# A change to a kernel

A Trainium2 kernel in raw Bass. Each change is traced through the code before it is run; then its result is given, and at the end why.

## The inputs

From the reference program:

~~~python
D_MODEL = 1024
BATCH = 1
SEQ = 256
DEPTH = 1
DEC_BATCH = 1
DEC_SEQ = 1024
PAST_LEN = 512
GRID_W = 64
HEAD_DIM = 64
ATTN_SCALE = HEAD_DIM ** -0.5
EPS = 1e-6
NA_HEADS = 8
NA_WIDTH = NA_HEADS * HEAD_DIM
NA_KH = 8
NA_KW = 16
NA_QCB = 16
NA_KCB = 32
NA_NCB = GRID_W // NA_QCB
WA_Q_HEADS = 8
WA_KV_HEADS = 2
WA_GROUP = WA_Q_HEADS // WA_KV_HEADS
WA_WIDTH = WA_Q_HEADS * HEAD_DIM
WA_KV_WIDTH = WA_KV_HEADS * HEAD_DIM
WINDOW = 128
WA_BLOCK = 128
ROPE_HALF = HEAD_DIM // 2
ROPE_BASE = 10000.0
IN_SPLITS = (NA_WIDTH, NA_WIDTH, NA_WIDTH, NA_WIDTH,
             WA_WIDTH, WA_KV_WIDTH, WA_KV_WIDTH, WA_WIDTH,
             D_MODEL, D_MODEL)
D_IN = 4 * NA_WIDTH + 2 * WA_WIDTH + 2 * WA_KV_WIDTH + 2 * D_MODEL
kernel_name = "hybrid_natten_swa_diffusion_step"
_drawn_inputs = setup_inputs
def setup_inputs(seed: int = 0) -> dict:
    key = jax.random.key(seed)
    ks = jax.random.split(key, 20)
    f32 = jnp.float32
    nrm = lambda k, shp, s: jax.random.normal(k, shp, f32) * s
    return {
        "x_prompt": nrm(ks[0], (BATCH, SEQ, D_MODEL), 1.0),
        "x_sample": nrm(ks[1], (DEC_BATCH, DEC_SEQ, D_MODEL), 1.0),
        "cache_a_k": nrm(ks[2], (DEC_BATCH, DEPTH, PAST_LEN, NA_HEADS, HEAD_DIM), 1.0),
        "cache_a_v": nrm(ks[3], (DEC_BATCH, DEPTH, PAST_LEN, NA_HEADS, HEAD_DIM), 1.0),
        "cache_b_k": nrm(ks[4], (DEC_BATCH, DEPTH, PAST_LEN, WA_KV_HEADS, HEAD_DIM), 1.0),
        "cache_b_v": nrm(ks[5], (DEC_BATCH, DEPTH, PAST_LEN, WA_KV_HEADS, HEAD_DIM), 1.0),
        "c": nrm(ks[6], (DEC_BATCH, D_MODEL), 1.0),
        "c_ctx": nrm(ks[7], (D_MODEL,), 1.0),
        "w_ada": nrm(ks[8], (DEPTH, D_MODEL, 3 * D_MODEL), D_MODEL ** -0.5),
        "b_ada": nrm(ks[9], (DEPTH, 3 * D_MODEL), 0.02),
        "w_in": nrm(ks[10], (DEPTH, D_MODEL, D_IN), D_MODEL ** -0.5),
        "rpb_a": nrm(ks[11], (DEPTH, NA_HEADS, 2 * NA_KH - 1, 2 * NA_KW - 1), 0.1),
        "sink_b": nrm(ks[12], (DEPTH, WA_Q_HEADS), 0.5),
        "w_br_a": nrm(ks[13], (DEPTH, NA_WIDTH, D_MODEL), NA_WIDTH ** -0.5),
        "w_br_b": nrm(ks[14], (DEPTH, WA_WIDTH, D_MODEL), WA_WIDTH ** -0.5),
        "w_out": nrm(ks[15], (DEPTH, D_MODEL, D_MODEL), D_MODEL ** -0.5),
        "final_norm_g": 1.0 + nrm(ks[16], (D_MODEL,), 0.02),
    }
def setup_inputs(seed=0):
    import zlib
    import numpy as np
    out = dict(_drawn_inputs(seed))
    spreads = {}
    factors = {'cache_a_k': 3.364,
     'cache_a_v': 3.015,
     'cache_b_k': 3.808,
     'cache_b_v': 3.406,
     'rpb_a': 64.0,
     'sink_b': 28.856,
     'final_norm_g': 8.197}
    for name, (base, spread) in spreads.items():
        noise = np.random.default_rng([zlib.crc32(name.encode()), seed]).standard_normal(out[name].shape)
        drawn = base * np.exp(spread * noise) if base else spread * noise
        out[name] = __import__('jax').numpy.asarray(drawn.astype(out[name].dtype))
    for name, factor in factors.items():
        out[name] = (out[name] * factor).astype(out[name].dtype)
    return out
~~~

## The kernel

This version passes the check below. Parts that the changes do not touch are left out, as marked.

~~~python
from contextlib import ExitStack
import numpy as np
import concourse.bass as bass
from concourse import mybir
F32 = mybir.dt.float32
F32R = mybir.dt.float32r
F16 = mybir.dt.float16
UP = 32768.0
HALF_UP = 16384.0
SUM_DOWN = 2.0 ** -24
SQUARE_DOWN = 2.0 ** -16
LEAST = 1e-13
# ... lines 13 to 18 left out
LAT, PROMPT = 1024, 256
TOK = LAT + PROMPT
# ... lines 21 to 33 left out
PAIRS = 4
EPS = 1e-6
QSCALE = -(HD ** -0.5)
KEY_SCALE = HD ** -0.5
BIG = 1e30
VH = 10
GROUPS = [(0, 512), (512, 512), (1024, 256)]
GATE_BLOCKS = 24
GPP = 3
UNITS9 = [(b, t0, n) for b in range(3) for t0, n in ((0, 428), (428, 426), (854, 426))]
UNITS10 = [(0, 0, 512), (0, 512, 384), (0, 896, 384), (1, 0, 384), (1, 384, 384), (1, 768, 512),
           (2, 0, 384), (2, 384, 384), (2, 768, 256), (2, 1024, 256)]
UNITS = [UNITS9] * (PAIRS - 1) + [UNITS10] * (PAIRS + 1)
UNIT0 = [sum(len(u) for u in UNITS[:p]) for p in range(2 * PAIRS + 1)]
ENDS = [[max(i for i, u in enumerate(units) if u[0] == b) + 1 for b in range(3)] for units in UNITS]
STEPS = 9
SAMPLES = STEPS - 1
NT = 7
SILU_BLOCKS = 8
def is_silu(p, u):
    return p * GPP + UNITS[p][u][0] < SILU_BLOCKS
def silus(units):
    every = [is_silu(p, u) for p in range(2 * PAIRS) for u in range(len(UNITS[p]))]
    return sum(every[:units])
# ... lines 58 to 66 stand in the diff
            mm = eng.matmul(out, lhs(a, k), rhs(b, k), start=(k == 0 and i == 0), stop=(k == n_k - 1 and i == 2))
    return mm
def front(nc, io, block, left, right, right_later, ident, scol, hm, hm_raw, wv, wkb, wt, wraw, craw, w_in, w_hi, w_lo, most):
    def sem(name):
        return nc.alloc_semaphore(name=name)
    cbs, modf, ss, rms, rstd, epsc = (left[n] for n in ("cbs", "modf", "ss", "rms", "rstd", "epsc"))
    ccol, bcol = cbs[:, 0:2 * KD].rearrange("p (k s) -> p k s", s=2), cbs[:, 2 * KD:4 * KD]
    x1, x2, h32, pick, pick_r = left["x1"], left["x2"], left["h32"], left["pick"], left["pick_r"]
    wada, x0 = right["wada"], right["x0"]
    cos, sin, raw, swp, rot = (right_later[n] for n in ("cos", "sin", "raw", "swp", "rot"))
    kst, vst, vout, kout, gw = (right_later[n] for n in ("kst", "vst", "vout", "kout", "gw"))
    mod_ps, t_ps, k_ps, v_ps = (right_later[n] for n in ("mod_ps", "t_ps", "k_ps", "v_ps"))
    junk = left["junk"]
    spare = vout[:, :, :].rearrange("p a b -> p (a b)")
    sel = cbs[:, 4 * KD:4 * KD + 2]
    rows = [hm_raw[:, 1, k, 832:1088] for k in range(KD)]
    cpad = hm_raw[:, 1, :, 1088:1120]
    gacc = x1[:, 2:4, :]
    gacc_hi, gacc_lo = right_later["gacc_hi"], wt[:, 1, :, :]
    grow = sin[0:2, :]
    brow = [raw[0:2, :], swp[0:2, :]]
    XG = [(0, 4), (4, 4), (8, 2)]
    NX = len(XG)
    PROMPT_G = NX - 1
    CHUNK = [(g, k) for g in range(NX) for k in range(KD)]
    TT = TOK // P
# ... lines 93 to 266 left out
    def _(pe):
# ... lines 268 to 291 left out
        def first_values(k, tiles):
            pe.wait_ge(lo_done, k + 1)
            pe.wait_ge(wv_lo, k // 2 + 1)
            for t in tiles:
# ... lines 296 to 382 left out
    def _(act):
        def square(g, t):
# ... lines 385 to 388 left out
            to = x1[:, t, :] if g == 0 else spare[:, 0:D] if (g, t) == (1, 2) else junk[:, :]
# ... lines 390 to 630 left out
        for u in range(16, 19):
            value(u)
            cached_max(u - 16)
        dve.wait_ge(table_in, 64)
        dve.wait_ge(g_mm, 1)
        for c in range(2):
            dve.tensor_tensor(grow[:, c * 512:(c + 1) * 512], t_ps[0:2, c, :], brow[c], ALU.add).then_inc(g_row, 1)
        value(19)
    return [(v_out[i], 16 * 2 * TT // 4) for i in range(4)] + [(out_done, 224), (v_max, 2 * TT + 3)], (v_hi, v_max)
SWAP16 = [(i + 16) % 32 for i in range(32)]
def pairs(nc, io, block, hm, ident, wt, wraw, craw, w_in, w_hi, w_lo, tiles, own, counts, earlier_stage, branch, earlier_sums=None, f=None):
    A = branch == "a"
    def sem(name):
        return nc.alloc_semaphore(name=f"{name}_{branch}")
    q1, q2, kk, kc, ost, otmp = (tiles[n] for n in ("q1", "q2", "kk", "kc", "ost", "otmp"))
    pr = [tiles["pr"], tiles["pr2"]]
    gst = craw[:, :].rearrange("p (u c) -> p u c", u=2)
    mn, nm, mx, den, rden = (tiles[n] for n in ("mn", "nm", "mx", "den", "rden"))
    sink, nsink, nsk, esk, den2 = (tiles[n] for n in ("sink", "nsink", "nsk", "esk", "den2"))
    s_ps, o_ps, d_ps = (tiles[n] for n in ("s_ps", "o_ps", "d_ps"))
    g_ps = o_ps[:, 1, :]
    f_ps = o_ps[:, 1, 2 * P:4 * P]
    pre, mx3, half_raw = tiles["pre"], tiles["mx3"], tiles["half"]
    PRE, SCALED, FACTORS = 32, 7, 12
# ... lines 655 to 661 stand in the diff
    VB = TOK // P
    vraw, v16, vc16 = (own[n] for n in ("vraw", "v16", "vc16"))
    if A:
        comb = own["comb"]
        kout = otmp[:, 0:PROMPT]
    else:
        band, raw, swp, cos, sin = (own[n] for n in ("band", "raw", "swp", "cos", "sin"))
        rot = tiles["rot_b"]
# ... lines 670 to 676 stand in the diff
    else:
        SPLITS = [(2, 0, 0), (3, 0, 2), (0, 1, 5), (1, 1, STEPS)]
        READY = [BEFORE - 1, BEFORE, BEFORE + 1, BEFORE + 2]
    LAST_AT = {2: 4, 3: 6}
    NG = PROJ * 3
    if A:
        PROJECTED = [(0, 0, 0), (0, 1, 1), (0, 2, 2), (1, 2, 3), (1, 0, 1), (1, 1, 3)]
    else:
        PROJECTED = [(0, 2, 0), (0, 0, 1), (0, 1, 3)]
    O_STORES = 1 if A else 2
    EARLY = 5 if A else 2
    TURNED = 2
    CACHE_AT = 1
    UNITS_AHEAD = 0 if A else 1
    BEHIND = 0 if A else 1
    PROMPT_AT = 5 if A else 1
    VALUES_AT = 3
    PROMPT_READY = 4 if A else 1
    GATED_AT = [1, 3, 5, 7]
    def tile(i, part, k):
        return wt[:, SLOT[i], part, k * P:(k + 1) * P]
    def ready(p, i):
        return p * TILES + READY[i]
    (craw_in, c_split, ckh, cvh, s_done, m_done, exp_done, r_done, ph_done, pl_done, v1_done, v_split, scale,
     pv_done, ot_done, o_done, d_done, g_done, proj_done, xa, xd, m1_done, den_done) = (counts[n] for n in COUNTS)
    g_out = [counts["g_out0"], counts["g_out1"]]
    xh_in, xl_in = [counts["xh_in0"], counts["xh_in1"]], [counts["xl_in0"], counts["xl_in1"]]
    v_in, o_out, x_used = sem("v_in"), sem("o_out"), sem("x_used")
    proj0, x0, m10 = (0, 0, 0) if A else (PAIRS * 6, PAIRS * 9, PAIRS * SAMPLES)
    if A:
        comb_in = [sem("comb_in0"), sem("comb_in1")]
        tanh_done = sem("tanh_done")
        ko_done, ko_out, q2_zero = (sem(n) for n in ("ko_done", "ko_out", "q2_zero"))
        stored, (v_hi, v_max) = earlier_stage
    else:
        tanh_done = None
        const_in, m3_done, esk_done = (sem(n) for n in ("const_in", "m3_done", "esk_done"))
        r_raw, r_swp, r_cos, r_sin, r_rot, nsk_done = (
            sem(n) for n in ("r_raw", "r_swp", "r_cos", "r_sin", "r_rot", "nsk_done"))
        o_out_a, ko_out_a = earlier_stage
    sink_in, kk_in = counts["sink_in"], [counts["kk_in0"], counts["kk_in1"]]
# ... lines 718 to 723 stand in the diff
    def grid(ap, r0, nr, c0, ncol):
        return ap[..., 0:LAT].rearrange("p (r c) -> p r c", c=GRID_W)[:, r0:r0 + nr, c0:c0 + ncol]
    def rows(ap, g):
        return ap.rearrange("p (r j c) -> p r j c", r=HALF_ROWS, c=CW) if A and g < 2 else ap
    def by_column(ap, g):
        if g == 2 or not A:
            return ap[..., GROUPS[g][0]:GROUPS[g][0] + GROUPS[g][1]]
        return ap[..., 0:LAT].rearrange("p (j r c) -> p r j c", r=ROWS, c=CW)[:, g * HALF_ROWS:(g + 1) * HALF_ROWS]
    def tile_of(s, t):
        return 2 * ((s - 1) % 4) + t if A else s - 1
    def near0(s, t):
        return max(tile_of(s, t) - 1, 0)
    def near_n(s, t):
        return min(tile_of(s, t) + 2, BLOCKS) - near0(s, t)
    def near_bank(s, t):
        return s_ps[:, 2 * t + 1, 0:near_n(s, t) * P]
    def blocks_of(s, t):
        return 4 if s == 0 else 4 + near_n(s, t)
    def scores_run(s, t):
        return s_ps[:, 2 * t:2 * t + 2, :].rearrange("p a b -> p (a b)")[:, 0:blocks_of(s, t) * P]
    def probs(n):
        return pr[n % 2]
    def probs_run(s, t, n):
# ... lines 747 to 817 left out
    def add_halves(dve, p, s):
# ... lines 819 to 825 left out
        if s == 0:
            for h in range(2):
                c = slice(2 * h * P, 2 * (h + 1) * P)
                last = dve.tensor_tensor(ost[HD * h:HD * h + HD, LAT:TOK], bank[0:HD, c], otmp[0:HD, c], ALU.add)
# ... lines 830 to 842 left out
    def _(sp):
# ... lines 844 to 849 left out
        def body(p, last):
            pb = p + base
            def load_tile(n):
                i, ahead, _ = SPLITS[n]
# ... lines 854 to 862 left out
                sp.wait_ge(w_lo, p * TILES + BEFORE + n)
                sp.dma_start(wraw[:, :], src).then_inc(w_in, 16)
            def load_half(hh):
                m, h = hh // 2, hh % 2
                src = io["w_br"][m] if m < KD else io["w_out"][:, m - KD, :]
                if hh > 0:
                    sp.wait_ge(sq_sum, SQUARED.index(("w", hh - 1)) + 1)
                sp.dma_start(half_raw[:, :], src[:, h * 512:(h + 1) * 512]).then_inc(pre_in, 16)
            def load_caches():
                for slot in range(2):
                    sp.wait_ge(g_out[slot], in_slot(slot, UNIT0[pb]) * 16)
                read = [i for i, e in enumerate(SQUARED) if e[0] == "g" and e[1] < silus(UNIT0[pb])]
                if read:
                    sp.wait_ge(sq_sum, read[-1] + 1)
                sp.dma_start(craw[:, 0:PAST], io["ck" + branch][p]).then_inc(craw_in, 16)
                sp.dma_start(craw[:, PAST:PAST + 4 * CH * HD], io["cv" + branch][p]).then_inc(craw_in, 16)
            def load_bias(h):
                sp.wait_ge(m_done, pb * 2 * STEPS)
                sp.dma_start(comb[:, h, :], io["bias"][2 * p + h]).then_inc(comb_in[h], 16)
            def load_values():
                if not fresh(p):
                    return
                if loads(p) > 0:
                    sp.wait_ge(v_split, loads(p))
                if A:
                    v = io["v_d"][0:LAT, :].rearrange("(r j c) n -> j r c n", r=ROWS, j=CB)
                    for j in range(CB):
                        sp.dma_start(vraw[:, j, :], v[j, :, :, p * P:(p + 1) * P]).then_inc(v_in, 16)
                    sp.dma_start(vraw[:, CB:VB, :], io["v_d"][LAT:TOK, p * P:(p + 1) * P].rearrange("(t p) n -> p t n", p=P)
                                 ).then_inc(v_in, 16)
                    return
                sp.wait_ge(pv_done, PAIRS * STEPS)
                c0 = NA_HEADS * HD + kv * HD
                sp.dma_start(vraw[:, :, :], io["v_d"][:, c0:c0 + HD].rearrange("(t p) n -> p t n", p=P)).then_inc(v_in, 16)
            kv = 0 if A else p // 2
            def load_keys(kv, h, c0, c1, done):
                sp.dma_start(kk[:, h, c0:c1].bitcast(F32), io["kb_d"][kv, h:h + 2, :, c0:c1].rearrange("a d t -> (a d) t")
                             ).then_inc(done, 16)
# ... lines 901 to 906 stand in the diff
                load_bias(0)
                load_bias(1)
            load_values()
            if last:
                for slot in range(2):
                    sp.wait_ge(g_out[slot], in_slot(slot, UNIT0[pb]) * 16)
                sp.wait_ge(o_out_a, PAIRS * 16)
                load_gt(sp, f, io, 0, 0)
                load_gt(sp, f, io, 0, 1)
                load_first_gate(sp, f, io, 0)
                load_first_sums(sp, f, io, 0)
            def turn(s, part):
                n = pb * STEPS + s
                src, done, landed = ((ph, ph_done, xh_in), (pl, pl_done, xl_in))[part]
                for t in range(2):
                    sp.wait_ge(done, 2 * n + t + 1)
                    if n > 0:
                        sp.wait_ge(landed[t], n * 16)
                    if n > 1:
                        sp.wait_ge(pv_done, n - 1)
                    k = blocks_of(s, t)
                    sp.dma_start_transpose(halves(part, n)[:, t, 0:k, :], src[:, t, 0:k * P]).then_inc(landed[t], 16)
            for s in range(STEPS):
# ... lines 930 to 936 stand in the diff
                if last and s == STEPS - 1:
                    sp.wait_ge(s_done, (pb + 1) * STEPS)
                    load_gt(sp, f, io, 0, 2)
                    load_weight(sp, f, io, 4)
# ... lines 941 to 952 stand in the diff
                if last and s == 1:
                    sp.wait_ge(x_used, p * NG + NG)
                    sp.wait_ge(o_out, p * 32)
                if last and 1 <= s < 3:
                    load_first_gate(sp, f, io, s)
                    load_first_sums(sp, f, io, s)
                if last and s == 4:
                    load_first_gate(sp, f, io, 3)
                if last and s == 5:
                    sp.wait_ge(o_out, p * 32 + 16)
                    load_first_sums(sp, f, io, 3)
                if last and s == 6:
                    sp.wait_ge(d_done, UNIT0[pb] + 7)
                    load_weight(sp, f, io, 2)
            if A and p == PAIRS - 1:
                sp.wait_ge(s_done, (pb + 1) * STEPS)
                load_keys(0, 1, 0, LAT, kk_in[1])
            if not A and p == 1:
                sp.wait_ge(s_done, (pb + 1) * STEPS)
                load_keys(1, 0, 0, LAT, kk_in[1])
                load_keys(1, 1, 0, LAT, kk_in[1])
        turns(sp, body)
    if A:
        @block.gpsimd
# ... lines 977 to 984 left out
    def _(pe):
        def body(p, last):
# ... lines 987 to 1001 left out
            def unit(u):
# ... lines 1003 to 1006 left out
                if UNIT0[pb] + u > 1:
                    pe.wait_ge(g_done, UNIT0[pb] + u - 1)
                mm = split_mm(pe, d_ps[:, (UNIT0[pb] + u) % 2, 0:n], lambda a, k: tile(i, a, k), lambda b, k: hm[:, b, k, t0:t0 + n], KD)
# ... lines 1010 to 1020 left out
            def scores(s):
                if s == 0:
# ... lines 1023 to 1025 left out
                    if not A:
                        pe.wait_ge(kk_in[0], (p // 2 + 1) * 32)
                else:
# ... lines 1029 to 1031 left out
                    if s == 1 and not A:
                        pe.wait_ge(r_raw, p * NG + NG)
                        pe.wait_ge(kk_in[1], 48 if p > 1 else 16)
# ... lines 1035 to 1049 left out
                for t in range(2):
                    if s == 0:
                        for head in range(2):
                            mm = score(s, t, prompt_scores(t, head), lambda h, r: kk[r, h, LAT:TOK], head)
# ... lines 1054 to 1092 left out
    def _(act):
# ... lines 1094 to 1098 left out
        def body(p, last):
# ... lines 1100 to 1111 left out
                act.wait_ge(v_in, (p + 1) * 16 * (CB + 1) if A else (p // 2 + 1) * 16)
                act.activation(v16[:, :, 0, :], vraw[:, :, :].rearrange("p b (h c) -> p (b h) c", c=HD), ACT.Copy,
                               scale=vs[:, 0:1]).then_inc(v1_done, 1)
            def projected(n, p=p):
                _, g, bank = PROJECTED[n]
                t0, tn = GROUPS[g]
                tok, bank = slice(t0, t0 + tn), s_ps[:, bank, 0:tn]
                act.wait_ge(proj_done, proj0 + p * NG + n + 1)
                if A and n < 3:
                    sign = -1.0 if g == 2 else 1.0
                    act.activation(by_column(q1[0:HD, 0, :], g), rows(bank[0:HD, :], g), ACT.Copy, scale=sign).then_inc(xa, 1)
                    act.wait_ge(xd, p * 9 + 2 * n + 1)
                    act.activation(by_column(q1[0:HD, 1, :], g), rows(bank[HD:P, :], g), ACT.Copy, scale=sign).then_inc(xa, 1)
                elif A:
                    act.activation(by_column(kk[0:HD, 0, :], g), rows(bank[0:HD, :], g), ACT.Copy).then_inc(xa, 1)
                else:
                    if g == 2:
                        act.wait_ge(x_used, p * NG)
                    else:
                        act.wait_ge(r_swp, p * 2 + g)
                    act.activation((rot if g == 2 else raw)[:, 0:tn], bank, ACT.Copy, scale=QSCALE).then_inc(r_raw, 1)
                    if n == PROMPT_AT:
                        exps(0)
                    if n == NG - 1:
# ... lines 1136 to 1141 stand in the diff
                        act.wait_ge(r_rot, p * 2 + g + 1)
                    for h in range(2):
                        act.activation(q1[0:HD, h, tok], rot[h * HD:(h + 1) * HD, 0:tn], ACT.Copy
                                       ).then_inc(xa, 1)
            def exps(s):
                for t in range(2):
                    n = pb * 2 * STEPS + 2 * s + t + 1
                    act.wait_ge(m_done, n)
                    if t == 0 and pb * STEPS + s > 1:
                        act.wait_ge(pl_done, (pb * STEPS + s - 1) * 2)
                    if s == 0:
                        for h in range(2):
                            c = 2 * t + h
                            ex = act.activation(prompt_part(probs(pb * STEPS), t, h), prompt_scores(t, h), ACT.Exp, bias=mx[:, c:c + 1],
                                                scale=-1.0, accum_out=den[:, c:c + 1])
                            if h == 1:
                                ex.then_inc(exp_done, 1)
                            if not A:
                                es = act.activation(esk[:, c:c + 1], nsk[:, h:h + 1], ACT.Exp, bias=mx[:, c:c + 1],
                                                    scale=-1.0)
                                if h == 1:
                                    es.then_inc(esk_done, 1)
                        continue
                    act.activation(probs_run(s, t, pb * STEPS + s), scores_run(s, t), ACT.Exp, bias=mx[:, t:t + 1], scale=-1.0,
# ... lines 1166 to 1184 left out
            def gate_out(u):
                b, t0, n = UNITS[pb][u]
                slot = GATE_SLOT[UNIT0[pb] + u]
                act.wait_ge(g_done, UNIT0[pb] + u + 1)
                act.dma_start(io["gates_d"][pb * GPP + b, :, t0:t0 + n], gst[:, slot, 0:n]).then_inc(g_out[slot], 16)
            def gate(u):
                n = UNITS[pb][u][2]
                before = UNIT0[pb] + u
# ... lines 1193 to 1197 left out
                act.activation(gst[:, slot, 0:n], d_ps[:, before % 2, 0:n], ACT.Tanh, scale=0.5
                               ).then_inc(tanh_done if is_silu(pb, u) else g_done, 1)
            def weights_square(hh):
                at = SQUARED.index(("w", hh))
                if at:
                    act.wait_ge(sq_sum, at)
                act.wait_ge(pre_in, (hh + 1) * 16)
                act.activation(junk[:, 0:512], half_raw[:, :], ACT.Square, scale=SQUARE_DOWN, accum_out=pre[:, hh:hh + 1]
                               ).then_inc(sq_sum, 1)
            def silu_square(u):
                n = UNITS[pb][u][2]
                before = UNIT0[pb] + u
                at = silus(before)
                order = SQUARED.index(("g", at))
                if order:
                    act.wait_ge(sq_sum, order)
                act.wait_ge(g_done, before + 1)
                act.activation(junk[:, 0:n], gst[:, GATE_SLOT[before], 0:n], ACT.Square, scale=SQUARE_DOWN,
                               accum_out=vmax[:, at:at + 1]).then_inc(sq_sum, 1)
            def tile_high(n):
                i = SPLITS[n][0]
                act.wait_ge(w_in, (p * TILES + BEFORE + n + 1) * 16)
                if A:
                    sem, value = [(proj_done, p * NG + 3), (proj_done, p * NG + 6), (d_done, UNIT0[pb] + ENDS[pb][0]),
                                  (d_done, UNIT0[pb] + ENDS[pb][1]), (d_done, UNIT0[pb] + ENDS[pb][2])][n]
                else:
                    sem, value = [(d_done, UNIT0[pb]), (d_done, UNIT0[pb] + ENDS[pb][0]), (proj_done, proj0 + p * NG + 3),
                                  (d_done, UNIT0[pb] + ENDS[pb][1 if last else 2])][n]
                act.wait_ge(sem, value)
                if last and n >= 2:
                    act.wait_ge(scale, SCALED + FACTORS)
                    act.activation(f["wb"][n - 2][:, 0, :], wraw[:, :], ACT.Copy, scale=f["fac"][:, OF_BRANCH]).then_inc(w_hi, 1)
                    return
                act.activation(wt[:, SLOT[i], 0, :], wraw[:, :], ACT.Copy, scale=KEY_SCALE if A and i == 1 else 1.0
                               ).then_inc(w_hi, 1)
            def tile_highs(s):
# ... lines 1234 to 1242 stand in the diff
                if A and n == PROMPT_AT:
                    exps(0)
                if n > 0 or p == 0:
                    projected(n)
                if n == CACHE_AT and A and p > 0:
                    split_keys()
                if A and n == (VALUES_AT if p > 0 else NG - 1):
                    split_values()
            if not A and fresh(p):
                split_values()
            if A:
                act.wait_ge(ko_done, p + 1)
                act.dma_start(io["new_ak"][p], kout[:, :]).then_inc(ko_out, 16)
            ahead = p < PAIRS - 1
            for s in range(STEPS):
                if s >= 2 + BEHIND:
                    low_half(act, p, s - 2 - BEHIND)
                if not A and p == 0 and s == ROOT_AT:
                    act.wait_ge(scale, SCALED + 2)
                    act.activation(mx3[:, 0:3], mx3[:, 0:3], ACT.Sqrt).then_inc(scale, 1)
                if last and s == 6:
                    act.wait_ge(o_done, pb * STEPS + 3)
                    act.dma_start(io["o_d"][pb, :, 0:2 * P], ost[:, 0:2 * P]).then_inc(o_out, 16)
                if s > 0:
                    exps(s)
                upper(s)
# ... lines 1269 to 1281 stand in the diff
            if last:
                return
            if BEHIND:
                low_half(act, p, STEPS - 3)
            if ahead:
                projected(0, p + 1)
            low_half(act, p, STEPS - 2)
            tile_highs(STEPS)
            if not A:
                act.wait_ge(o_done, pb * STEPS + STEPS - 1)
                act.dma_start(io["o_d"][pb, :, 0:LAT - P], ost[:, 0:LAT - P]).then_inc(o_out, 16)
            low_half(act, p, STEPS - 1)
            act.wait_ge(o_done, (pb + 1) * STEPS)
            t0 = 0 if A else LAT - P
            act.dma_start(io["o_d"][pb, :, t0:TOK], ost[:, t0:TOK]).then_inc(o_out, 16)
        turns(act, body)
    @block.vector
    def _(dve):
        if A:
            for done, count in stored:
                dve.wait_ge(done, count)
        else:
            dve.wait_ge(sink_in, 16)
            dve.tensor_scalar(nsink[:, :], sink[:, :], -1.0, None, ALU.mult).then_inc(nsk_done, 1)
            dve.wait_ge(nsk_done, 1)
        def body(p, last):
# ... lines 1308 to 1403 left out
            def minima(s):
# ... lines 1405 to 1407 left out
                if A:
                    h = (s - 1) // 4
                    dve.wait_ge(comb_in[h], (p + 1) * 16)
                    dve.wait_ge(m1_done, p * SAMPLES + s)
                    least = mn
                else:
# ... lines 1414 to 1416 left out
                    dve.wait_ge(m3_done, p * SAMPLES + s)
# ... lines 1418 to 1478 left out
            def times_linear(u):
                n = UNITS[pb][u][2]
                before = UNIT0[pb] + u
                slot = gst[:, GATE_SLOT[before], 0:n]
                dve.wait_ge(tanh_done, silus(before + 1))
                dve.scalar_tensor_tensor(out=slot, in0=slot, scalar=1.0, in1=d_ps[:, before % 2, 0:n],
                                         op0=ALU.add, op1=ALU.mult).then_inc(g_done, 1)
            def all_maxima():
                dve.wait_ge(sq_sum, len(SQUARED))
                dve.tensor_reduce(mx3[:, 0:2], pre[:, :].rearrange("p (w h) -> p w h", w=2), AX.X, ALU.max).then_inc(scale, 1)
                dve.tensor_reduce(mx3[:, 2:3], vmax[:, 0:silus(UNIT0[PAIRS])], AX.X, ALU.max).then_inc(scale, 1)
# ... lines 1490 to 1494 left out
            def all_factors():
                fac, mul3 = f["fac"], tiles["mul3"]
# ... lines 1497 to 1500 left out
                dve.reciprocal(fac[:, 0:3], mul3[:, 0:3]).then_inc(scale, 1)
                dve.tensor_tensor(mul3[:, 3:4], mul3[:, 0:1], mul3[:, 1:2], ALU.mult).then_inc(scale, 1)
                dve.wait_ge(scale, SCALED + 9)
                dve.tensor_tensor(mul3[:, 4:5], mul3[:, 3:4], mul3[:, 2:3], ALU.mult).then_inc(scale, 1)
                dve.wait_ge(scale, SCALED + 10)
                dve.scalar_tensor_tensor(out=fac[:, OF_RESULT], in0=mul3[:, 4:5], scalar=1.0 / SUM_DOWN, in1=sc[:, :],
                                         op0=ALU.mult, op1=ALU.mult).then_inc(scale, 1)
                dve.memset(fac[:, OF_MERGED], SUM_DOWN).then_inc(scale, 1)
            def tile_low(n):
                i = SPLITS[n][0]
                dve.wait_ge(w_hi, p * TILES + BEFORE + n + 1)
                if last and n >= 2:
                    dve.scalar_tensor_tensor(out=f["wb"][n - 2][:, 1, :], in0=wraw[:, :], scalar=f["fac"][:, OF_BRANCH],
                                             in1=f["wb"][n - 2][:, 0, :], op0=ALU.mult, op1=ALU.subtract).then_inc(w_lo, 1)
                    return
                if A and i == 1:
                    dve.scalar_tensor_tensor(out=wt[:, SLOT[i], 1, :], in0=wraw[:, :], scalar=KEY_SCALE,
                                             in1=wt[:, SLOT[i], 0, :].bitcast(F32), op0=ALU.mult, op1=ALU.subtract
                                             ).then_inc(w_lo, 1)
                else:
                    dve.tensor_tensor(wt[:, SLOT[i], 1, :], wraw[:, :], wt[:, SLOT[i], 0, :].bitcast(F32), ALU.subtract
                                      ).then_inc(w_lo, 1)
            def tile_lows(s):
# ... lines 1524 to 1531 stand in the diff
                if n == CACHE_AT and fresh(p) and not (A and p > 0):
                    split_keys()
                if n == PROMPT_AT:
                    prompt_minima()
                if n > 0 or p == 0:
                    projected(n)
                if A and p == 0 and n == 2:
                    over_partitions()
                if A and p == 0 and n == 4:
                    scale_factors()
                if n == CACHE_AT and A and p > 0:
                    split_keys()
                if A and n == (VALUES_AT if p > 0 else NG - 1):
                    split_cached_values()
                    split_fresh_values()
                if n == PROMPT_AT:
                    scales(0, 0)
            if not A and fresh(p):
                split_cached_values()
            ahead = p < PAIRS - 1
            for s in range(STEPS):
                if A and s > 0 and is_silu(pb, s - 1):
                    times_linear(s - 1)
                if s > 0:
                    minima(s)
                if s == 1 and not A and fresh(p):
                    split_fresh_values()
                if s >= 2 and not BEHIND:
                    add_halves(dve, p, s - 2)
                if s > 0:
                    if BEHIND:
                        lower(s - 1, (0,))
                    scales(s, 0)
                    if BEHIND:
                        lower(s - 1, (1,))
                    else:
                        tile_lows(s - 1)
                    scales(s, 1)
                if not BEHIND:
                    lower(s)
                elif s > 0:
# ... lines 1573 to 1578 stand in the diff
                        all_factors()
                if last and s in GATED_AT:
                    first_gated(dve, f, GATED_AT.index(s))
            if BEHIND:
                lower(STEPS - 1)
            tile_lows(STEPS - 1)
            if last:
                return
            if BEHIND:
                add_halves(dve, p, STEPS - 3)
            if A and is_silu(pb, STEPS - 1):
                times_linear(STEPS - 1)
            if ahead:
                projected(0, p + 1)
            add_halves(dve, p, STEPS - 2)
            tile_lows(STEPS)
            add_halves(dve, p, STEPS - 1)
        turns(dve, body)
    return o_out, (ko_out if A else x_used), (weighted, low_half, add_halves, ost)
CT = 256
PIECES = 4
OF_BRANCH, OF_OUT, OF_SUMS, OF_RESULT, OF_MERGED = (slice(i, i + 1) for i in range(5))
GSLOTS = 4
EARLY_GATES, LATE_GATES = 2, 6
CHUNKS_ = TOK // CT
# ... lines 1604 to 1654 left out
def finish_tables(nc, own):
    def sem(name):
        return nc.alloc_semaphore(name=f"{name}_f")
    f = dict(own)
# ... lines 1659 to 1664 left out
def finish(nc, io, block, f, counts, w_lo, o_out_a, ko_out, o_out, x_used, sums):
# ... lines 1666 to 1704 left out
    def _(sp):
# ... lines 1706 to 1725 left out
        sp.wait_ge(w_lo, TILES_TOTAL)
        load_w(6)
        load_gt(sp, f, io, 0, 5)
        for slot in range(2):
            sp.wait_ge(g_out[slot], in_slot(slot, UNIT0[ALL]) * 16)
# ... lines 1731 to 1777 left out
    def _(act):
# ... lines 1779 to 1784 left out
        act.wait_ge(d_done, UNIT0[ALL])
# ... lines 1786 to 1794 left out
        def body(i, first, last):
# ... lines 1796 to 1798 left out
            for j in range(KD):
# ... lines 1800 to 1804 left out
                if first and j == 0:
                    act.wait_ge(o_done, ALL * STEPS)
                    act.dma_start(io["o_d"][ALL - 1, :, LAT - P:TOK], ost[:, LAT - P:TOK]).then_inc(o_out, 16)
# ... lines 1808 to 1848 left out
    def _(pe):
        pe.wait_ge(exp_done, ALL * 2 * STEPS)
        def body(i, first, last):
            def branch(j, br):
                if first and br == 0:
                    if j < 2:
                        pe.wait_ge(w_lo, TILES_TOTAL - 1 + j)
# ... lines 1856 to 1878 left out
            if first:
                pe.wait_ge(o_done, ALL * STEPS)
                pe.wait_ge(g_done, UNIT0[ALL])
# ... lines 1882 to 2001 left out
            if not last:
                for n in range(2 if first else 0, PIECES):
                    gate_o(i + 1, n)
            if first:
                dve.wait_ge(gain_in, 16)
            dve.wait_ge(gate_in, (i + 1) * 16)
            for e in range(2):
                dve.wait_ge(x_in[e], (i + 1) * 16)
                if not first:
                    dve.wait_ge(y_out[e], i * 16)
                if last and e == 1:
                    tail(i)
                    continue
                for n in range(2):
                    half = slice(n * 512, (n + 1) * 512)
                    dve.wait_ge(y_mm, i * 4 + 2 * e + n + 1)
                    dve.scalar_tensor_tensor(out=y[:, e, half], in0=y_ps[:, e, half], scalar=f["fac"][:, OF_RESULT],
                                             in1=gate[:, half], op0=ALU.mult, op1=ALU.mult).then_inc(gated, 1)
                    dve.wait_ge(gated, i * 4 + 2 * e + n + 1)
                    dve.tensor_tensor(y[:, e, half], y[:, e, half], x[:, e, half], ALU.add).then_inc(res, 1)
                if last:
                    scaled(i, e)
        turns(dve, body)
# ... lines 2025 to 2031 stand in the diff
    w_in, w_hi, w_lo = (nc.alloc_semaphore(name=n) for n in ("w_in", "w_hi", "w_lo"))
    def sb(stack, name, shape, dt=F32, side="left"):
        return stack.enter_context(nc.sbuf_tensor(name, shape, dt, side=side))
    def ps(stack, name, shape):
        return stack.enter_context(nc.psum_tensor(name, shape, F32))
    with ExitStack() as ctx:
        most = {n: sb(ctx, n, shape) for n, shape in (
            ("vmax", [P, 24]), ("ones", [P, P]), ("gm", [P, 1]), ("g1", [P, 1]), ("vs", [P, 1]), ("gs", [P, 1]),
            ("sc", [P, 1]), ("pre", [P, 32]), ("mx3", [P, 8]), ("fac", [P, 8]), ("mul3", [P, 8]))}
        with ExitStack() as cached:
            most["cst"] = sb(cached, "cst", [P, CACHED])
        turn = {n: sb(ctx, n, shape, dt) for n, shape, dt in (
            ("ph", [P, 2, NT * P], F16), ("pl", [P, 2, NT * P], F16), ("pr2", [P, 2, NT * P], F32))}
        sb(ctx, "spare", [P, BOTTOM - 4 * NT * P - 24 - P - 5 * 8 - 32 - 3 * 8])
        with ExitStack() as early:
            hm_raw = sb(early, "h_raw", [P, 2, KD, TOK])
        hm = sb(ctx, "h", [P, 2, KD, TOK], F32R)
        ident = sb(ctx, "ident_sb", [P, P])
        with ExitStack() as first:
            small = {n: sb(first, n, shape, side="right") for n, shape in (
                ("cbs", [P, 4 * KD + 2]), ("scol", [P, KD, 2]), ("modf", [P, 2 * KD, 2]),
                ("ss", [P, 12]), ("rms", [P, 12]), ("rstd", [P, 12]), ("epsc", [P, 1]), ("pick", [P, 4]))}
            small["pick_r"] = sb(first, "pick_r", [P, 4], F32R, "right")
            small["junk"] = sb(first, "junk", [P, D], mybir.dt.bfloat16, "right")
# ... lines 2056 to 2061 left out
            wt = sb(ctx, "wt", [P, 3, 2, D], F32R)
# ... lines 2063 to 2066 left out
            later.update({n: sb(first, n, shape, dt, "right") for n, shape, dt in (
                ("gacc_hi", [P, 2, D], F32R), ("raw", [P, 512], F32), ("swp", [P, 512], F32),
                ("rot", [P, 512], F32), ("kst", [P, 2, TOK], F32R), ("vout", [P, 2, VH * HD], F32),
# ... lines 2070 to 2073 left out
        tiles = {n: sb(ctx, n, shape, dt) for n, shape, dt in (
            ("q1", [P, 2, TOK], F32R), ("q2", [P, 2, TOK], F32R), ("kk", [P, 2, TOK], F32R), ("kc", [P, 2, PAST], F32R),
            ("ost", [P, TOK], F32), ("otmp", [P, 4 * P], F32), ("mn", [P, 4], F32),
# ... lines 2077 to 2079 left out
            ("pr", [P, 2, NT * P], F32), ("rot_b", [P, 512], F32), ("spare_p", [P, 256], F32), ("xh", [P, 2, 2, NT, P], F16), ("xl", [P, 2, 2, NT, P], F16))}
        tiles.update(turn, **most)
        psum = ExitStack()
        for n, shape in (("s_ps", [P, 4, 512]), ("o_ps", [P, 2, 512]), ("d_ps", [P, 2, 512])):
            tiles[n] = ps(psum, f"{n}_pairs", shape)
        psum.close()
        with ExitStack() as region:
            own_a = {n: sb(region, n + "_a", shape, dt) for n, shape, dt in (
                ("vraw", [P, BLOCKS + 2, 2 * HD], F32), ("v16", [P, 2 * BLOCKS + 4, 2, HD], F16),
                ("vc16", [P, 8, 2, HD], F16), ("gap", [P, 512], F32), ("comb", [P, 2, NB + 2 * EDGE], F32))}
        tiles["half"] = own_a["gap"]
        with ExitStack() as region:
            own_b = {n: sb(region, n + "_b", shape, dt) for n, shape, dt in (
                ("vraw", [P, BLOCKS + 2, HD], F32), ("v16", [P, BLOCKS + 2, 2, HD], F16),
                ("vc16", [P, 4, 2, HD], F16), ("band", [P, NB], F32), ("pad", [P, 128], F32), ("gap", [P, 2048], F32), ("raw", [P, 512], F32), ("swp", [P, 512], F32),
                ("cos", [P, LAT], F32), ("sin", [P, LAT], F32))}
    with ExitStack() as ctx:
        sb(ctx, "turned", [P, BOTTOM])
        wb = [sb(ctx, f"wb{j}", [P, 4, D], F16) for j in range(2, KD - 1)]
        with ExitStack() as early:
            unused = sb(early, "unused", [P, KD, TOK])
# ... lines 2101 to 2127 left out
        own_f.update(wb=wb, wo=wo, stage=[wraw[:, :], craw[:, :], x[:, 0, :], x[:, 1, :]], unused=unused)
        own_f["fac"] = most["fac"]
    own_f.update({n: tiles["norm_f"][:, 2 * i:2 * i + 2] for i, n in enumerate(("ss", "rms", "rstd", "epsc"))})
    counts = {n: nc.alloc_semaphore(name=n + "_pairs") for n in COUNTS + ("g_out0", "g_out1", "sink_in", "kk_in0", "kk_in1", "xh_in0", "xh_in1", "xl_in0", "xl_in1", "pre_in", "sq_sum")}
    f = finish_tables(nc, own_f)
    with nc.Block() as block:
        stored, taken = front(nc, io, block, left, right, later, ident, small["scol"], hm, hm_raw, wv, wkb, wt, wraw, craw,
                              w_in, w_hi, w_lo, most)
        o_out_a, ko_out, sums_a = pairs(nc, io, block, hm, ident, wt, wraw, craw, w_in, w_hi, w_lo, tiles, own_a, counts,
                                (stored, taken), "a")
        o_out, x_used, sums_b = pairs(nc, io, block, hm, ident, wt, wraw, craw, w_in, w_hi, w_lo, tiles, own_b, counts,
# ... lines 2139 to 2201 left out
SCRATCH = {"v_d": [TOK, VH * HD], "kb_d": [2, 3, HD, TOK], "gates_d": [GATE_BLOCKS, P, TOK],
           "o_d": [KD, P, TOK], "gate_d": [2, D]}
OUTS = {"y": [TOK, D], "new_ak": [PAIRS, P, PROMPT], "new_av": [PROMPT, 8 * HD], "new_bk": [P, PROMPT],
# ... lines 2205 to 2224 left out
~~~

## The check

Each version is built for the chip and then run in the instruction-level simulator with its race detector on. The run must end, and the outputs must be finite and agree with the reference within bounds. A version can fail by a data race, a semaphore race, a deadlock, NaN or inf, wrong values, a read of memory that it has not written, or a refusal by the build. The simulator fills memory that was never written with NaN and refuses most reads of bytes that still belong to an earlier tile.

## Change 1, to the kernel above

~~~diff
--- before.py
+++ after.py
@@ -58,9 +58,14 @@
 GATE_SLOT = [(UNIT0[p] + u) % 2 if p < PAIRS else u % 2 for p in range(2 * PAIRS) for u in range(len(UNITS[p]))]
 def in_slot(slot, units):
     return GATE_SLOT[:units].count(slot)
+HALVES = PAIRS * SAMPLES
+LATE_HALVES = (HALVES - 2, HALVES - 1)
+def squared_under(p, s):
+    hh = p * SAMPLES + s - 2
+    return [hh] if s >= 1 and hh >= 0 and hh not in LATE_HALVES else []
 SQUARED = [e for p in range(PAIRS) for s in range(STEPS)
-           for e in ([("w", p * SAMPLES + s - 2)] if s >= 1 and p * SAMPLES + s >= 2 else [])
-           + ([("g", silus(UNIT0[p] + s))] if is_silu(p, s) else [])] + [("w", PAIRS * SAMPLES - 1)]
+           for e in [("w", hh) for hh in squared_under(p, s)]
+           + ([("g", silus(UNIT0[p] + s))] if is_silu(p, s) else [])] + [("w", hh) for hh in LATE_HALVES]
 def split_mm(eng, out, lhs, rhs, n_k, first=0, last=None):
     for k in range(first, n_k if last is None else last):
         for i, (a, b) in enumerate(((0, 0), (0, 1), (1, 0))):
@@ -655,7 +660,7 @@
     MAXIMA_AT, SPREAD_AT = (0, 5), (1, 2)
     ROOT_AT = 5
     pre_in, sq_sum = counts["pre_in"], counts["sq_sum"]
-    junk = tiles["rot_b"]
+    junk = tiles["rot_b"] if A else own["gap"][:, 1536:2048]
     vmax, ones, gm, g1, vs, gs, sc = (tiles[n] for n in ("vmax", "ones", "gm", "g1", "vs", "gs", "sc"))
     ph, pl, xh, xl = (tiles[n] for n in ("ph", "pl", "xh", "xl"))
     CH = 2 if A else 1
@@ -670,7 +675,7 @@
     PROJ = 2 if A else 1
     TILES = PROJ + GPP
     SLOT = [0, 1, 2, 0, 1] if A else [0, 2, 1, 2]
-    BEFORE = 3 if A else 3 + 5 * PAIRS
+    BEFORE = 3 if A else 2 + 5 * PAIRS
     if A:
         SPLITS = [(3, 0, 1), (4, 0, 3), (2, 1, 5), (0, 1, 7), (1, 1, STEPS)]
         READY = [BEFORE - 1, BEFORE, BEFORE - 2, BEFORE + 1, BEFORE + 2]
@@ -718,6 +723,8 @@
     base = 0 if A else PAIRS
     def split_at(n, p):
         at = SPLITS[n][2]
+        if A and p == PAIRS - 1 and SPLITS[n][0] == 1:
+            return None
         if not A and p == PAIRS - 1 and n in LAST_AT:
             return LAST_AT[n]
         return at - 1 if at == STEPS and A and p < PAIRS - 1 else at
@@ -901,6 +908,8 @@
             if fresh(p):
                 load_caches()
             load_tile(0)
+            if not A and p == 0:
+                load_half(LATE_HALVES[0])
             if A:
                 for done, count in stored:
                     sp.wait_ge(done, count)
@@ -930,7 +939,7 @@
                 if BEHIND:
                     turn(s, 0)
                 for n in range(1, len(SPLITS)):
-                    if split_at(n - 1, p) + 1 == s:
+                    if split_at(n, p) is not None and split_at(n - 1, p) + 1 == s:
                         load_tile(n)
                 if not BEHIND:
                     turn(s, 0)
@@ -941,12 +950,14 @@
                 if last and s == 7:
                     load_weight(sp, f, io, 3)
                 turn(s, 1)
-                if A and s >= 1:
+                if A and s >= 1 and p * SAMPLES + s - 1 not in LATE_HALVES:
                     load_half(p * SAMPLES + s - 1)
-                if A and p == PAIRS - 1 and s == 5:
-                    load_keys(0, 0, 0, TOK, kk_in[0])
+                if not A and (p, s) == (0, 1):
+                    load_half(LATE_HALVES[1])
                 if A and p == PAIRS - 1 and s == 6:
                     load_keys(0, 1, LAT, TOK, kk_in[0])
+                if A and p == PAIRS - 1 and s == 7:
+                    load_keys(0, 0, 0, TOK, kk_in[0])
                 if not A and p == 1 and s == 6:
                     load_keys(1, 0, LAT, TOK, kk_in[0])
                     load_keys(1, 1, LAT, TOK, kk_in[0])
@@ -1136,6 +1147,8 @@
                         gate(0)
                         gate_out(0)
                         tile_highs(0)
+                        if p == 0:
+                            weights_square(LATE_HALVES[0])
                     if g == 2:
                         act.wait_ge(r_raw, p * 3 + n + 1)
                     else:
@@ -1234,9 +1247,6 @@
                 for n in range(len(SPLITS)):
                     if split_at(n, p) == s:
                         tile_high(n)
-            if not A and p == 0:
-                weights_square(PRE - 1)
-                act.wait_ge(sq_sum, len(SQUARED))
             for n in range(NG):
                 if n == CACHE_AT and fresh(p) and not (A and p > 0):
                     split_keys()
@@ -1269,13 +1279,15 @@
                 gate(s + UNITS_AHEAD)
                 if A:
                     tile_highs(s)
-                    if s >= 1 and p * SAMPLES + s >= 2:
-                        weights_square(p * SAMPLES + s - 2)
+                    for hh in squared_under(p, s):
+                        weights_square(hh)
                 gate_out(s + UNITS_AHEAD)
                 if A and is_silu(pb, s):
                     silu_square(s)
                 if not A and s > 0:
                     tile_highs(s)
+                if not A and (p, s) == (0, 2):
+                    weights_square(LATE_HALVES[1])
             if A and not ahead:
                 gate(STEPS)
                 gate_out(STEPS)
@@ -1524,8 +1536,6 @@
                 for n in range(len(SPLITS)):
                     if split_at(n, p) == s:
                         tile_low(n)
-            if not A and p == 0:
-                all_maxima()
             for n in range(NG):
                 if A and p == 0 and n == 0:
                     most_of_all()
@@ -1573,6 +1583,8 @@
                     tile_lows(s - 1)
                     if s >= 3:
                         add_halves(dve, p, s - 3)
+                    if (p, s) == (0, ROOT_AT - 1):
+                        all_maxima()
                     if (p, s - 3) == MAXIMA_AT:
                         maxima_over_partitions()
                     if (p, s - 3) == SPREAD_AT:
@@ -2025,7 +2037,7 @@
 COUNTS = ("craw_in", "c_split", "ckh", "cvh", "s_done", "m_done", "exp_done", "r_done", "ph_done", "pl_done",
           "v1_done", "v_split", "scale", "pv_done", "ot_done", "o_done", "d_done", "g_done", "proj_done", "xa", "xd",
           "m1_done", "den_done")
-TILES_TOTAL = 3 + 5 * PAIRS + 4 * PAIRS
+TILES_TOTAL = 2 + 5 * PAIRS + 4 * PAIRS
 GAP2 = 344
 CACHED, BOTTOM = 2560, 3840
 def build(nc, io):
~~~

### Trace

1. Hunks, in order.
 - `LATE_HALVES` = (30, 31); `squared_under` and `SQUARED` are rewritten.
 - `junk` in B becomes `own["gap"][:, 1536:2048]`.
 - B's `BEFORE` goes from 23 to 22.
 - `split_at` returns None for A, p=3, tile i=1; `load_tile` skips it.
 - SP loads half 30 at the start of B p=0 and half 31 at B (0,1).
 - `load_keys(0, 0, 0, TOK)` moves from s=5 to s=7.
 - ACT squares half 30 in `projected(2)` and half 31 at B (0,2); the leading square and the wait `sq_sum >= len(SQUARED)` go.
 - DVE runs `all_maxima` at B (0,4).
 - `TILES_TOTAL` goes from 39 to 38.

2. `SQUARED`. At (0,1) hh = -1, so nothing; (0,2) gives 0; (1,1) gives 7; (3,7) gives 29; (3,8) gives 30, excluded. The tail appends 30 and 31. The list has 32 w entries and 24 g entries (9+9+6 silus), 56 in all. Order and indices equal the former ones: w29 at 53, w30 at 54, w31 at 55. The ACT loop of A iterates the same function, so emission matches the list.

3. Tile counts in A p=3. `SPLITS` n=0..3 give counts 15+3+n+1 = 19, 20, 21, 22. n=4 is never loaded, raised or lowered: `split_at(n, p) is not None` stops SP, and None == s is false in `tile_highs` and `tile_lows`. No n-1 in the load loop is 4, so None + 1 never arises. After A, `w_in` = 22*16 and `w_hi` = `w_lo` = 22. B p=0 n=0 waits `w_lo >= 22` before its load and `w_in >= 23*16` after it. These agree.

4. Was the dropped tile used by B? A's i=1 lands in slot 1. B's `SLOT` is [0, 2, 1, 2]: its projection sits in slot 0 (A's n=3, count 22), its first gate block in slot 2 (A's i=2, n=2, count 21), and slot 1 is refilled by B's own n=0. Nothing in B reads A's last K tile.

5. `READY` as counts: for B p>=1, i=0 is prepared at p-1, n=2, count 4p+21, equal to `ready(p, 0)`. i=1 gives 4p+22, i=2 gives 4p+23, i=3 gives 4p+24. All right. For p=0, however, `ready(0, 0)` = 21 while slot 0 is lowered by count 22. Formerly it was 22. Is the projection of B p=0 then unordered with `tile_low(3)` of A p=3?

6. Follow it. That low is emitted on DVE at s=8 through `tile_lows(s - 1)`, split 7. After it on DVE comes `lower(8)`, whose `pl_done` SP's `turn(8, 1)` awaits before incrementing `xl_in`; the probability-value product of step 8 consumes that. DVE is strict FIFO by the Trainium skill's page on TensorE, and this kernel itself relies on a later increment covering earlier work (`if h == 1: ex.then_inc(exp_done, 1)`). So once PE has run step 8's product, slot 0 is finished. A p=3 has no `projected(0, p + 1)`, so the natural PE order is product first, then B's projection. The PE body's tail is left out, so this rests on mirrored ACT and DVE tails, where `low_half(8)` and `add_halves(8)` close A. The weak wait is covered by that chain, with some remaining doubt.

7. End counts. B totals 22+16 = 38 = `TILES_TOTAL`. `finish` waits 37 for j=0 and 38 for j=1; B p=3 n=2 ends at 12+22+3 = 37 and n=3 at 38. Agreed.

8. Half 30. SP waits `sq_sum >= 54`, reached by ACT at A (3,7). The load brings `pre_in` to 31*16. ACT's square waits `sq_sum >= 54` and `pre_in >= 496`. Earlier loads are each behind a square that waited on its predecessor, so no partial DMA count can satisfy it.

9. Half 31. SP at (0,1) waits `sq_sum >= 55`, incremented in `projected(2)`, before ACT's step 0. ACT at (0,2) waits `pre_in >= 512`. Can that lock? SP reaches the load after `turn(1, 1)`, needing DVE's `lower(1)` in its step 2, which needs `minima(2)` and ACT's `exps(2)`. ACT issues `exps(2)` and `upper(2)` ahead of the square. `load_tile(1)` at s=1 needs `w_lo` 23 from DVE's `tile_lows(0)`, also earlier. No cycle shows.

10. Bytes. `half_raw` is A's gap at words 1280+1280+512 = 3072 to 3584 of the region, with `BLOCKS` = 8. B's gap begins at 640+640+256+NB+128 = 1664+NB; `NB` is left out. At three tiles, 384, it spans 2048 to 4096, so half_raw is gap[1024:1536] and junk the adjoining 3584 to 4096. Junk then covers the start of A's `comb`. Its last readers finish before `m_done` of step 8, awaited by ACT's `exps(8)`. Junk is fp32, 512 wide, written only, matching `half_raw`'s 512 columns.

11. The removed wait. `rot_b` was junk in A; ACT now writes it in B's `projected(0)` with no `sq_sum` wait. Is w29's junk write still ordered? w29 precedes `exps(8)` on ACT; step 8's products need `exp_done`, and ACT waits `o_done >= (pb + 1) * STEPS` at the end of A p=3. FIFO completion plus that wait orders it. DVE's uses of `rot_b` follow ACT's write through `r_raw`.

12. Maxima. DVE at (0,4) waits `sq_sum >= 56`, reached by ACT at (0,2). The two reduces take `scale` from 7 to 9, which ACT's `Sqrt` at s=5 awaits as `SCALED + 2`. `MAXIMA_AT` runs at s=8. The call lies in the `elif s > 0` branch, so only B enters it. Order of `scale` is preserved. The 24 columns of `vmax` and 32 of `pre` are all written by then.

13. Keys. `kk_in[0]` gets 16 at s=6 and 16 at s=7; PE waits 32, the full sum, so order does not matter. Head 0 of `kk` was last used at s=4, and moving the overwrite later only adds distance. `kk_in[1]` is untouched.

14. Weighing. Counts, squares and the scale chain agree. The riskiest access is PE's read of slot 0 under `ready(0, 0)` = 21, closed by DVE order ahead of `lower(8)` and `turn(8, 1)`'s `sp.wait_ge(done, ...)`. The forecast is a pass; the main alternative is a data race there.

Verdict before the run: it passes the check (chance of passing: 77 in 100).

### Result

The version failed with a data race.

~~~text
RaceCondition: Single-core race (core 0)
READ(wt) without proper synchronization with prior op WRITE(wt) which is DVE instruction #719, but this READ is only synchronized with DVE instructions through #715.
Prior Instruction I-7274 : DVE TensorTensor wait:S[w_hi]>=22 out=[dt.float32r@wt_set+1024:[[6144, 128], [1, 1024]]] in=[dt.float32@wraw_set:[[1024, 128], [1, 1024]], dt.float32@wt_set:[[6144, 128], [1, 1024]]] op=AluOpType.subtract  update:S[w_lo]++1
Current Instruction I-7957 :  PE Matmult out=[dt.float32@s_ps_pairs_set:[[2048, 128], [1, 256]]] in=[dt.float32r@h_set+1024:[[20480, 128], [1, 256]], dt.float32r@wt_set+1024:[[6144, 128], [1, 128]]] start_tensor_calc=False stop_tensor_calc=False tile_size=(128, 128) tile_position=(0, 0) 
~~~

## Trying a fix

Step 5 names it. DVE #719, waiting `w_hi` 22, writes slot 0 (`wt_set+1024`) and makes `w_lo` 22; PE I-7957 is ordered only through #715, since `ready(0, 0)` is 21. Step 6's chain does not cover it. Branch B's floor must be `BEFORE`; later pairs' counts are right.

~~~diff
--- before.py
+++ after.py
@@ -702,5 +702,5 @@
         return wt[:, SLOT[i], part, k * P:(k + 1) * P]
     def ready(p, i):
-        return p * TILES + READY[i]
+        return max(p * TILES + READY[i], 0 if A else BEFORE)
     (craw_in, c_split, ckh, cvh, s_done, m_done, exp_done, r_done, ph_done, pl_done, v1_done, v_split, scale,
      pv_done, ot_done, o_done, d_done, g_done, proj_done, xa, xd, m1_done, den_done) = (counts[n] for n in COUNTS)
~~~

B's first projection now waits for `w_lo` 22, the increment of the very write in the message. Only `ready(0, 0)` changes: the next smallest count in B is already 22, and A keeps its counts. Count 22 comes from A's step 8 and needs no B work, so no deadlock is expected. What remains is a second fault hidden behind the first, such as in the moved squares or the shared gap bytes. Chance of passing: 85 in 100.

The patched version passed the check.

The run confirms that B's floor of `BEFORE` orders PE's first projection after the low half of slot 0, and no second fault shows; the patched version was not run on a chip. The patch cures the fault. It gives up only a start one count too early and keeps the whole change, though no hunk was tested alone. The PE lines that call `ready` are left out; that the projection waits on `w_lo` for its count is inferred from the message and from the pass of a patch that alters nothing else. No other printed threshold needs mending.

## Why change 1 failed

A read by one engine of a slot that another engine refills must be ordered after the slot's last write, by a wait for the count which that write's increment brings or by another chain of waits that comes after it. The rule comes from the message and the code. Before the change `ready(0, 0)` was 23-1 = 22, exactly the count of A's n=3 tile. The removed tile came after that one in the sequence, so `BEFORE` had to drop while this one threshold had to stay. The Trainium skill's architecture page says engines run in parallel and synchronize only through semaphores, so a chip could multiply with stale low halves; that is not run.

The trace in hindsight. Step 5 found the defect, with 21 awaited and 22 needed. Step 6 then dismissed it by assuming that "the natural PE order is product first, then B's projection". No printed PE line says so. The message refutes it: had PE passed the step 8 product, it would have been ordered past `lower(8)`, which DVE issues after `tile_lows(s - 1)`, instead of only through #715.

The printed code pointed the other way. `pairs` takes `earlier_sums=None` and returns `(weighted, low_half, add_halves, ost)`, bound to `sums_a`, so A's last products are likely handed on to B's body. `finish` shows the same pattern: it takes `sums`, and its PE starts with a wait on `exp_done`, with `o_done` awaited later.

The ACT and DVE tails that step 6 mirrored do not fix PE's order. Step 14 relied on the same closure. The counts in steps 2, 3, 7 and 8 hold on recount, and the patched version needed none of them altered.

To carry over. When a change removes one item from a counted sequence and shifts the base constant, recompute every threshold derived from that constant against the increment that fills its slot. If one falls short, accept another chain only when the code shows each link of it, the waiting engine's own order included.
